# A change to a kernel

A Trainium2 kernel in Tile. Each change is traced through the code before it is run; then its result is given, and at the end why.

## The inputs

From the reference program:

~~~python
D_MODEL = 2048
BATCH = 1
SEQ = 256
DEPTH = 1
DEC_BATCH = 8
DEC_SEQ = 4
PAST_LEN = 2048
PAGE_SIZE = 128
D_MIX = D_MODEL
D_CONV = D_MIX // 2
N_CONV_HEADS = 4
D_POOL = D_MIX - D_CONV
N_POOL_GROUPS = 4
POOL_GROUP_W = D_POOL // N_POOL_GROUPS
POOL_WINDOWS = (2, 4, 8, 16)
POOL_MAX = 16
CONV_W = 31
D_FF = 4 * D_MODEL
D_IN = 2 * D_CONV + D_POOL
EPS = 1e-6
kernel_name = "hymba_style_conformer_conv_multiscale_pool_decoder_step"
_drawn_inputs = setup_inputs
def setup_inputs(seed: int = 0) -> dict:
    key = jax.random.key(seed)
    ks = jax.random.split(key, 20)
    n = jax.random.normal
    f32 = jnp.float32
    return {
        "x_prompt": n(ks[0], (BATCH, SEQ, D_MODEL), f32),
        "x_sample": n(ks[1], (DEC_BATCH, DEC_SEQ, D_MODEL), f32),
        "state_conv": 0.5 * n(ks[2], (DEPTH, DEC_BATCH, CONV_W - 1, D_CONV), f32),
        "state_pool": n(ks[3], (DEPTH, DEC_BATCH, POOL_MAX - 1, D_POOL), f32),
        "norm1_g": 1.0 + 0.02 * n(ks[4], (DEPTH, D_MODEL), f32),
        "w_in": n(ks[5], (DEPTH, D_MODEL, D_IN), f32) * D_MODEL ** -0.5,
        "b_in": 0.02 * n(ks[6], (DEPTH, D_IN), f32),
        "conv_w": n(ks[7], (DEPTH, CONV_W, D_CONV), f32) * CONV_W ** -0.5,
        "conv_b": 0.02 * n(ks[8], (DEPTH, D_CONV), f32),
        "ln_g": 1.0 + 0.02 * n(ks[9], (DEPTH, D_CONV), f32),
        "ln_b": 0.02 * n(ks[10], (DEPTH, D_CONV), f32),
        "pool_w": n(ks[11], (DEPTH, N_POOL_GROUPS, POOL_GROUP_W, POOL_GROUP_W), f32) * POOL_GROUP_W ** -0.5,
        "pool_scale": 1.0 + 0.1 * n(ks[12], (DEPTH, D_POOL), f32),
        "w_out": n(ks[13], (DEPTH, D_MIX, D_MODEL), f32) * D_MIX ** -0.5,
        "norm2_g": 1.0 + 0.02 * n(ks[14], (DEPTH, D_MODEL), f32),
        "w_ff1": n(ks[15], (DEPTH, D_MODEL, D_FF), f32) * D_MODEL ** -0.5,
        "w_ff2": n(ks[16], (DEPTH, D_FF, D_MODEL), f32) * D_FF ** -0.5,
        "norm_f": 1.0 + 0.02 * n(ks[17], (D_MODEL,), f32),
    }
def setup_inputs(seed=0):
    import zlib
    import numpy as np
    out = dict(_drawn_inputs(seed))
    spreads = {}
    factors = {'conv_b': 3.792, 'ln_g': 6.448, 'ln_b': 7.948, 'norm2_g': 3.435, 'norm_f': 2.812}
    for name, (base, spread) in spreads.items():
        noise = np.random.default_rng([zlib.crc32(name.encode()), seed]).standard_normal(out[name].shape)
        drawn = base * np.exp(spread * noise) if base else spread * noise
        out[name] = __import__('jax').numpy.asarray(drawn.astype(out[name].dtype))
    for name, factor in factors.items():
        out[name] = (out[name] * factor).astype(out[name].dtype)
    return out
~~~

## The kernel

This version passes the check below.

~~~python
from contextlib import ExitStack, contextmanager
import concourse.bass as bass
import concourse.tile as tile
from concourse import mybir
from concourse._compat import with_exitstack
from concourse.masks import make_identity
F32 = mybir.dt.float32
F32R = mybir.dt.float32r
AF = mybir.ActivationFunctionType
ALU = mybir.AluOpType
AX = mybir.AxisListType
PSUM = bass.MemoryType.PSUM
P = 128
D = 2048
SEQ = 256
NB, NS = 8, 4
T = SEQ + NB * NS
TB = T // 3
DC = DP = 1024
DFF = 8192
CW = 31
CH = CW - 1
PH = 15
EPS = 1e-6
KT = D // P
N8 = DC // P
WINDOWS = (2, 4, 8, 16)
FCH = 2048
US = CH + NS
UO = CH + SEQ
UL = UO + NB * US
ZS = PH + NS
ZO = PH + SEQ
ZL = ZO + NB * ZS
LATER = 1000000
VEC = (("norm1_g", 16), ("b_in", 24), ("conv_b", 8), ("ln_g", 8), ("ln_b", 8), ("pool_scale", 8), ("norm2_g", 16), ("norm_f", 16))
OFF, NV = {}, 0
for _k, _n in VEC:
    OFF[_k] = NV
    NV += _n
CWO = NV
NV += N8 * CW
@with_exitstack
def trunk_kernel(ctx: ExitStack, tc: tile.TileContext, io):
    nc = tc.nc
    const = ctx.enter_context(tc.tile_pool(name="const", bufs=1))
    rowp = ctx.enter_context(tc.tile_pool(name="rowp", bufs=4))
    wraw = ctx.enter_context(tc.tile_pool(name="wraw", bufs=3))
    wspl = ctx.enter_context(tc.tile_pool(name="wspl", bufs=4))
    actp = ctx.enter_context(tc.tile_pool(name="actp", bufs=64))
    tmpp = ctx.enter_context(tc.tile_pool(name="tmpp", bufs=8))
    prdp = ctx.enter_context(tc.tile_pool(name="prdp", bufs=2))
    acc = ctx.enter_context(tc.tile_pool(name="acc", bufs=4, space=PSUM))
    cvp = ctx.enter_context(tc.tile_pool(name="cvp", bufs=2, space=PSUM))
    msp = ctx.enter_context(tc.tile_pool(name="msp", bufs=2, space=PSUM))
    seen = {}
    def nm(s):
        seen[s] = seen.get(s, 0) + 1
        return f"{s}{seen[s]}"
    @contextmanager
    def later(by=LATER):
        tc.cur_priority += by
        yield
        tc.cur_priority -= by
    def row(name):
        return rowp.tile([P, T], F32, name=nm(name), tag="row")
    def act(name, dt=F32R):
        return actp.tile([P, T], dt, name=nm(name), tag="act")
    def tmp(name, n=T):
        return tmpp.tile([P, n], F32, name=nm(name), tag="tmp", padded_shape=[P, ZL])
    def ms(name, n=512):
        return msp.tile([P, n], F32, name=nm(name), tag="ms", padded_shape=[P, 512])
    def f32(t):
        return t[:].bitcast(F32)
    def samples(ap, n):
        return ap.rearrange("p (b t) -> p b t", t=n)
    vec = const.tile([P, NV], F32, name="vec")
    xT = const.tile([P, KT, T], F32, name="xT")
    u_all = const.tile([P, N8, UL], F32, name="u_all")
    z_all = const.tile([P, N8, ZL], F32, name="z_all")
    def v(key, j):
        return vec[:, OFF[key] + j : OFF[key] + j + 1]
    def load(src):
        raw = wraw.tile([P, 8, 256], F32, name=nm("wr"), tag="wr")
        nc.sync.dma_start(raw, src)
        return raw
    w_in = io["w_in"][0].rearrange("(k p) n -> p k n", p=P)
    def pair_src(i, k0, n):
        return w_in[:, k0 : k0 + n, 0 : 2 * DC].rearrange("p k (s c q) -> p k s c q", s=2, q=P)[:, :, :, i, :]
    def load_pair(i, kb, pieces=1, between=()):
        raw = wraw.tile([P, 8, 2, P], F32, name=nm("wr"), tag="wr")
        n = 8 // pieces
        for a in range(pieces):
            for s in range(2):
                nc.sync.dma_start(raw[:, a * n : (a + 1) * n, s, :], pair_src(i, 8 * kb + a * n, n)[:, :, s, :])
            if a < len(between):
                between[a]()
        return raw[:].rearrange("p k s q -> p k (s q)")
    nc.sync.dma_start(vec, io["vec"])
    def load_x(q):
        nc.sync.dma_start(xT[:, 4 * q : 4 * q + 4, :], io["xT"][:, 4 * q : 4 * q + 4, :])
    load_x(0)
    raw0 = load_pair(0, 0, 2, (lambda: load_x(1), lambda: load_x(2)))
    raw1 = load_pair(0, 1, 2, (lambda: load_x(3),))
    ident = const.tile([TB, TB], F32, name="ident")
    make_identity(nc, ident)
    ones = const.tile([P, P], F32, name="ones")
    nc.vector.memset(ones, 1.0)
    rcnt = const.tile([P, PH], F32, name="rcnt")
    for t in range(PH):
        nc.gpsimd.memset(rcnt[:, t : t + 1], 1.0 / (t + 1))
    nc.gpsimd.memset(u_all[:, :, 0:CH], 0.0)
    nc.gpsimd.memset(z_all[:, :, 0:PH], 0.0)
    def rsqrt_rows(total, scale):
        pt = ms("pt", 3)
        for j in range(3):
            nc.tensor.matmul(pt[:TB, j : j + 1], total[:, j * TB : (j + 1) * TB], ones[:, 0:1], start=True, stop=True)
        s = [const.tile([TB, 3], F32, name=nm("st")) for _ in range(4)]
        nc.vector.tensor_scalar(s[0], pt[:TB, 0:3], scale, EPS, op0=ALU.mult, op1=ALU.add)
        nc.scalar.activation(s[1], s[0], AF.Sqrt)
        nc.vector.reciprocal(s[2], s[1])
        nc.vector.tensor_tensor(s[3], s[2], s[2], op=ALU.mult)
        nc.vector.scalar_tensor_tensor(out=s[3], in0=s[3], scalar=-0.5, in1=s[0], op0=ALU.mult, op1=ALU.mult)
        nc.vector.scalar_tensor_tensor(out=s[2], in0=s[3], scalar=1.5, in1=s[2], op0=ALU.add, op1=ALU.mult)
        dg = tmp("dg")
        for j in range(3):
            nc.vector.tensor_scalar(dg[:TB, j * TB : (j + 1) * TB], ident, s[2][:, j : j + 1], None, op0=ALU.mult)
        pr = ms("pr")
        nc.tensor.matmul(pr[:, :T], ones[:TB, :], dg[:TB, :], start=True, stop=True)
        return pr
    turn = {"n": 0}
    def split(raw, share=0):
        parts = []
        for h in range(2):
            hi = wspl.tile([P, 4, 256], F32R, name=nm("whi"), tag="whi")
            lo = wspl.tile([P, 4, 256], F32R, name=nm("wlo"), tag="wlo")
            src = raw[:, 4 * h : 4 * h + 4, :]
            nc.scalar.copy(hi, src)
            turn["n"] += share
            if turn["n"] >= 8:
                turn["n"] -= 8
                eng = nc.gpsimd
            else:
                eng = nc.vector
            eng.tensor_tensor(lo, src, f32(hi), op=ALU.subtract)
            parts.append((hi, lo))
        def get(k, m):
            hi, lo = parts[k // 4]
            return hi[:, k % 4, m * P : (m + 1) * P], lo[:, k % 4, m * P : (m + 1) * P]
        return get
    def gemm(banks, gets, rhs, m_outer=False):
        n = len(rhs)
        order = [(k, m) for k in range(n) for m in range(len(banks))]
        if m_outer:
            order.sort(key=lambda km: km[1])
        for k, m in order:
            (xh, xl), b = rhs[k], banks[m][:, :T]
            wh, wl = gets[k // 8](k % 8, m)
            nc.tensor.matmul(b, wh, xh, start=k == 0, stop=False)
            nc.tensor.matmul(b, wh, xl, start=False, stop=False)
            nc.tensor.matmul(b, wl, xh, start=False, stop=k == n - 1)
    def bank2():
        return [acc.tile([P, 512], F32, name=nm("ac"), tag="ac") for _ in range(2)]
    hx = []
    for k in range(KT):
        hh, hl = act("hh"), act("hl")
        nc.scalar.activation(hh, xT[:, k, :], AF.Copy, scale=v("norm1_g", k))
        nc.vector.scalar_tensor_tensor(out=hl, in0=xT[:, k, :], scalar=v("norm1_g", k), in1=f32(hh), op0=ALU.mult, op1=ALU.subtract)
        hx.append((hh, hl))
    SH = 3
    gets0 = [split(raw0, SH), split(raw1, SH)]
    ssx = row("ssx")
    sq4 = prdp.tile([P, 2, T], F32, name=nm("sq4"), tag="prd", padded_shape=[P, 2, 496])
    for q in range(8):
        if q == 0:
            nc.gpsimd.tensor_tensor(sq4, xT[:, 0:2, :], xT[:, 0:2, :], op=ALU.mult)
        else:
            sq = prdp.tile([P, 2, T], F32, name=nm("sqx"), tag="prd", padded_shape=[P, 2, 496])
            nc.scalar.activation(sq, xT[:, 2 * q : 2 * q + 2, :], AF.Square)
            nc.gpsimd.tensor_tensor(sq4, sq4, sq, op=ALU.add)
    nc.gpsimd.tensor_tensor(ssx, sq4[:, 0, :], sq4[:, 1, :], op=ALU.add)
    rb = row("rb")
    cs = []
    sum_c = row("sum_c")
    for i in range(N8):
        gets = gets0 if i == 0 else [split(load_pair(i, kb), SH) for kb in range(2)]
        if i == 0:
            nc.sync.dma_start(u_all[:, :, UO:UL], io["hist_c"])
        if i == 4:
            nc.sync.dma_start(z_all[:, :, ZO:ZL], io["hist_p"])
        bk = bank2()
        gemm(bk, gets, hx)
        if i == 0:
            nc.scalar.copy(rb, rsqrt_rows(ssx, 1.0 / D)[:, :T])
        up = u_all[:, i, 0:UO]
        us = samples(u_all[:, i, UO:UL], US)
        ta, tg = tmp("ta"), tmp("tg")
        nc.vector.tensor_tensor(tg, bk[1][:, :T], rb, op=ALU.mult)
        nc.vector.tensor_tensor(ta, bk[0][:, :T], rb, op=ALU.mult)
        nc.scalar.activation(tg, tg, AF.Sigmoid, bias=v("b_in", 8 + i))
        for out, a, b in ((up[:, CH:UO], ta[:, :SEQ], tg[:, :SEQ]), (us[:, :, CH:US], samples(ta[:, SEQ:T], NS), samples(tg[:, SEQ:T], NS))):
            nc.vector.scalar_tensor_tensor(out=out, in0=a, scalar=v("b_in", i), in1=b, op0=ALU.add, op1=ALU.mult)
        c = act("c", F32)
        with later():
            pc = cvp.tile([P, SEQ], F32, name=nm("pc"), tag="cv", padded_shape=[P, 512])
            cwv = vec[:, CWO + i * CW : CWO + (i + 1) * CW]
            nc.vector.tensor_scalar(pc, up[:, 0:SEQ], cwv[:, 0:1], v("conv_b", i), op0=ALU.mult, op1=ALU.add)
            for w in range(1, CW):
                dst = pc if w < CW - 1 else c[:, 0:SEQ]
                nc.vector.scalar_tensor_tensor(out=dst, in0=up[:, w : w + SEQ], scalar=cwv[:, w : w + 1], in1=pc, op0=ALU.mult, op1=ALU.add)
            prd = prdp.tile([P, NB, NS, CW], F32, name=nm("prd"), tag="prd", padded_shape=[P, NB, NS, CW])
            for t in range(NS):
                nc.gpsimd.tensor_tensor(prd[:, :, t, :], us[:, :, t : t + CW], cwv[:, None, :].to_broadcast([P, NB, CW]), op=ALU.mult)
            cso = c[:, SEQ:T]
            nc.vector.tensor_reduce(samples(cso, NS), prd, axis=AX.X, op=ALU.add)
            nc.scalar.activation(cso, cso, AF.Identity, bias=v("conv_b", i))
            if i == 0:
                nc.gpsimd.tensor_copy(sum_c, c)
            else:
                nc.gpsimd.tensor_tensor(sum_c, sum_c, c, op=ALU.add)
        cs.append(c)
    with later(2 * LATER):
        nc.gpsimd.dma_start(io["u_out"], u_all[:, :, UO - CH : UL])
    order = (3, 2, 1, 0)
    dd = {}
    for g in order:
        gets = []
        for kb in range(2):
            c0 = 2 * DC + g * 256
            gets.append(split(load(w_in[:, 8 * kb : 8 * kb + 8, c0 : c0 + 256]), SH))
        bk = bank2()
        gemm(bk, gets, hx)
        for m in range(2):
            i = 2 * g + m
            z = z_all[:, i, :]
            zs = samples(z[:, ZO:ZL], ZS)
            tz = tmp("tz")
            nc.vector.tensor_tensor(tz, bk[m][:, :T], rb, op=ALU.mult)
            nc.scalar.activation(z[:, PH:ZO], tz[:, 0:SEQ], AF.Identity, bias=v("b_in", 16 + i))
            nc.scalar.activation(zs[:, :, PH:ZS], samples(tz[:, SEQ:T], NS), AF.Identity, bias=v("b_in", 16 + i))
            s, w = z, 1
            while w < WINDOWS[g]:
                s2 = tmp("s", ZL)
                nc.gpsimd.tensor_tensor(s2[:, 2 * w - 1 :], s[:, 2 * w - 1 :], s[:, w - 1 : ZL - w], op=ALU.add)
                s, w = s2, 2 * w
            d = tmp("d")
            ss = samples(s[:, ZO:ZL], ZS)
            nc.vector.scalar_tensor_tensor(out=d[:, 0:SEQ], in0=s[:, PH:ZO], scalar=1.0 / w, in1=z[:, PH:ZO], op0=ALU.mult, op1=ALU.subtract)
            nc.vector.scalar_tensor_tensor(
                out=samples(d[:, SEQ:T], NS), in0=ss[:, :, PH:], scalar=1.0 / w, in1=zs[:, :, PH:], op0=ALU.mult, op1=ALU.subtract
            )
            e = tmp("e", PH)
            nc.gpsimd.tensor_tensor(e[:, 0 : w - 1], s[:, PH : PH + w - 1], rcnt[:, 0 : w - 1], op=ALU.mult)
            nc.gpsimd.tensor_tensor(d[:, 0 : w - 1], e[:, 0 : w - 1], z[:, PH : PH + w - 1], op=ALU.subtract)
            dh, dl = act("dh"), act("dl")
            nc.scalar.copy(dh, d)
            nc.vector.tensor_tensor(dl, d, f32(dh), op=ALU.subtract)
            dd[i] = (dh, dl)
    with later(2 * LATER):
        nc.gpsimd.dma_start(io["z_out"], z_all[:, :, ZO - PH : ZL])
    getp = split(load(io["pool_w"][0].rearrange("g (k p) e -> p (g k) e", p=P)), SH)
    mixp = {}
    for g in order:
        bk = bank2()
        gemm(bk, [lambda k, m, g=g: getp(2 * g + k, m)], [dd[2 * g], dd[2 * g + 1]])
        for m in range(2):
            i = 2 * g + m
            mh, ml = act("ph"), act("pl")
            nc.scalar.activation(mh, bk[m][:, :T], AF.Copy, scale=v("pool_scale", i))
            nc.vector.scalar_tensor_tensor(out=ml, in0=bk[m][:, :T], scalar=v("pool_scale", i), in1=f32(mh), op0=ALU.mult, op1=ALU.subtract)
            mixp[i] = (mh, ml)
    w_out = io["w_out"][0].rearrange("(k p) n -> p k n", p=P)
    korder = [2 * g + m for g in order for m in range(2)]
    for g in range(8):
        get = split(load(w_out[:, 8:16, g * 256 : (g + 1) * 256]), SH)
        bk = bank2()
        gemm(bk, [lambda k, m, get=get: get(korder[k], m)], [mixp[k] for k in korder])
        for m in range(2):
            nc.vector.tensor_tensor(xT[:, 2 * g + m, :], xT[:, 2 * g + m, :], bk[m][:, :T], op=ALU.add)
    pmean = ms("pmean")
    nc.tensor.matmul(pmean[:, :T], ones, sum_c, start=True, stop=True)
    mean = row("mean")
    nc.scalar.mul(mean, pmean[:, :T], 1.0 / DC)
    ssc = row("ssc")
    for i in range(N8):
        nc.vector.tensor_tensor(cs[i], cs[i], mean, op=ALU.subtract)
        if i == 0:
            nc.scalar.activation(ssc, cs[i], AF.Square)
        else:
            q = tmp("q")
            nc.scalar.activation(q, cs[i], AF.Square)
            nc.vector.tensor_tensor(ssc, ssc, q, op=ALU.add)
    rl = rsqrt_rows(ssc, 1.0 / DC)
    mixc = []
    for i in range(N8):
        n = tmp("n")
        nc.vector.tensor_tensor(n, cs[i], rl[:, :T], op=ALU.mult)
        mh, ml = act("mh"), act("ml")
        cc = tmp("cc")
        nc.scalar.activation(cc, n, AF.Silu, bias=v("ln_b", i), scale=v("ln_g", i))
        nc.scalar.copy(mh, cc)
        nc.gpsimd.tensor_tensor(ml, cc, f32(mh), op=ALU.subtract)
        mixc.append((mh, ml))
    x1 = []
    ss2 = row("ss2")
    for g in range(8):
        get = split(load(w_out[:, 0:8, g * 256 : (g + 1) * 256]))
        bk = bank2()
        gemm(bk, [get], mixc)
        for m in range(2):
            k = 2 * g + m
            xk = xT[:, k, :]
            nc.vector.tensor_tensor(xk, xk, bk[m][:, :T], op=ALU.add)
            ah, al = act("ah"), act("al")
            nc.scalar.activation(ah, xk, AF.Copy, scale=v("norm2_g", k))
            nc.vector.scalar_tensor_tensor(out=al, in0=xk, scalar=v("norm2_g", k), in1=f32(ah), op0=ALU.mult, op1=ALU.subtract)
            x1.append((ah, al))
            if k == 0:
                nc.scalar.activation(ss2, xk, AF.Square)
            else:
                q = tmp("q")
                nc.scalar.activation(q, xk, AF.Square)
                nc.gpsimd.tensor_tensor(ss2, ss2, q, op=ALU.add)
    r2 = row("r2")
    w1 = io["w_ff1"][0].rearrange("(k p) n -> p k n", p=P)
    w2 = io["w_ff2"][0].rearrange("(k p) n -> p k n", p=P)
    ssf = row("ssf")
    for ch in range(DFF // FCH):
        fx = []
        for g in range(FCH // 256):
            c0 = ch * FCH + g * 256
            gets = [split(load(w1[:, 8 * kb : 8 * kb + 8, c0 : c0 + 256])) for kb in range(2)]
            bk = bank2()
            gemm(bk, gets, x1)
            if ch == 0 and g == 0:
                nc.scalar.copy(r2, rsqrt_rows(ss2, 1.0 / D)[:, :T])
            for m in range(2):
                t = tmp("t")
                nc.vector.scalar_tensor_tensor(out=t, in0=bk[m][:, :T], scalar=0.0, in1=r2, op0=ALU.max, op1=ALU.mult)
                f = tmp("f")
                nc.scalar.activation(f, t, AF.Square)
                fh, fl = act("fh"), act("fl")
                nc.scalar.copy(fh, f)
                nc.vector.tensor_tensor(fl, f, f32(fh), op=ALU.subtract)
                fx.append((fh, fl))
        last = ch == DFF // FCH - 1
        for g in range(8):
            k0 = ch * KT
            gets = [split(load(w2[:, k0 + 8 * kb : k0 + 8 * kb + 8, g * 256 : (g + 1) * 256])) for kb in range(2)]
            bk = bank2()
            gemm(bk, gets, fx, m_outer=last and g == 7)
            for m in range(2):
                k = 2 * g + m
                xk = xT[:, k, :]
                nc.vector.tensor_tensor(xk, xk, bk[m][:, :T], op=ALU.add)
                if last:
                    if k == 0:
                        nc.scalar.activation(ssf, xk, AF.Square)
                    else:
                        q = tmp("q")
                        nc.scalar.activation(q, xk, AF.Square)
                        nc.vector.tensor_tensor(ssf, ssf, q, op=ALU.add)
                    nc.scalar.activation(xk, xk, AF.Copy, scale=v("norm_f", k))
    rf = rsqrt_rows(ssf, 1.0 / D)
    for k0, n in ((0, 2), (2, 4), (6, 4), (10, 4), (14, 2)):
        xk = xT[:, k0 : k0 + n, :]
        nc.vector.tensor_tensor(xk, xk, rf[:, None, :T].to_broadcast([P, n, T]), op=ALU.mult)
        nc.sync.dma_start(io["yT"][:, k0 : k0 + n, :], xk)
def kernel(**inputs):
    import numpy as np
    import concourse.bacc as _bacc
    import concourse.tile as _tile
    from concourse import mybir as _mybir
    from concourse.bass_utils import run_bass_kernel_spmd as _run
    a = {k: np.asarray(x) for k, x in inputs.items()}
    def cols(x):
        return x.reshape(-1, P).T
    def history(x, room):
        h = x.shape[1]
        x = np.pad(x, ((0, 0), (0, NS), (0, 0))).reshape(NB, room, N8, P)
        return x.transpose(3, 2, 0, 1).reshape(P, N8, NB * room)
    conv_w = a["conv_w"][0].reshape(CW, N8, P).transpose(2, 1, 0).reshape(P, N8 * CW)
    x = np.concatenate([a["x_prompt"].reshape(SEQ, D), a["x_sample"].reshape(NB * NS, D)])
    arrays = {
        "vec": np.concatenate([cols(a[k].reshape(-1)) for k, _ in VEC] + [conv_w], axis=1),
        "xT": x.T.reshape(KT, P, T).transpose(1, 0, 2),
        "hist_c": history(a["state_conv"][0], US),
        "hist_p": history(a["state_pool"][0], ZS),
        **{k: a[k] for k in ("w_in", "pool_w", "w_out", "w_ff1", "w_ff2")},
    }
    arrays = {f"in_{k}": np.ascontiguousarray(x) for k, x in arrays.items()}
    outs = {"yT": (P, KT, T), "u_out": (P, N8, UL - UO + CH), "z_out": (P, N8, ZL - ZO + PH)}
    nc = _bacc.Bacc("TRN2", target_bir_lowering=False, num_devices=1)
    io = {k[3:]: nc.dram_tensor(k, x.shape, _mybir.dt.from_np(x.dtype), kind="ExternalInput").ap() for k, x in arrays.items()}
    for k, shape in outs.items():
        io[k] = nc.dram_tensor(f"out_{k}", shape, F32, kind="ExternalOutput").ap()
    with _tile.TileContext(nc) as tc:
        trunk_kernel(tc, io)
    r = _run(nc, [arrays], core_ids=[0]).results[0]
    y = r["out_yT"].transpose(1, 0, 2).reshape(D, T).T
    def state(x, h):
        x = x.transpose(2, 1, 0).reshape(-1, N8 * P)
        return x[None, None, :h], x[h:].reshape(1, NB, h + NS, N8 * P)[:, :, NS:]
    cp, cs = state(r["out_u_out"], CH)
    pp, ps = state(r["out_z_out"], PH)
    return tuple(np.ascontiguousarray(o) for o in (y[:SEQ].reshape(1, SEQ, D), y[SEQ:].reshape(NB, NS, D), cp, pp, cs, ps))
~~~

## The check

Each version is built for the chip and then run in the instruction-level simulator with its race detector on. The run must end, and the outputs must be finite and agree with the reference within bounds. A version can fail by a data race, a semaphore race, a deadlock, NaN or inf, wrong values, a read of memory that it has not written, or a refusal by the build. The simulator fills memory that was never written with NaN and refuses most reads of bytes that still belong to an earlier tile. Tile gives a tile its slot at its first write; tiles of one tag take their slots in the order in which the code first writes them, while other ready work may be reordered; a deadlock over slots is found when the kernel is built.

## Change 1, to the kernel above

~~~diff
--- before.py
+++ after.py
@@ -47,7 +47,7 @@
     rowp = ctx.enter_context(tc.tile_pool(name="rowp", bufs=4))
     wraw = ctx.enter_context(tc.tile_pool(name="wraw", bufs=3))
     wspl = ctx.enter_context(tc.tile_pool(name="wspl", bufs=4))
-    actp = ctx.enter_context(tc.tile_pool(name="actp", bufs=64))
+    actp = ctx.enter_context(tc.tile_pool(name="actp", bufs=56))
     tmpp = ctx.enter_context(tc.tile_pool(name="tmpp", bufs=8))
     prdp = ctx.enter_context(tc.tile_pool(name="prdp", bufs=2))
     acc = ctx.enter_context(tc.tile_pool(name="acc", bufs=4, space=PSUM))
@@ -64,8 +64,8 @@
         tc.cur_priority -= by
     def row(name):
         return rowp.tile([P, T], F32, name=nm(name), tag="row")
-    def act(name, dt=F32R):
-        return actp.tile([P, T], dt, name=nm(name), tag="act")
+    def act(name):
+        return actp.tile([P, T], F32R, name=nm(name), tag="act")
     def tmp(name, n=T):
         return tmpp.tile([P, n], F32, name=nm(name), tag="tmp", padded_shape=[P, ZL])
     def ms(name, n=512):
@@ -78,6 +78,7 @@
     xT = const.tile([P, KT, T], F32, name="xT")
     u_all = const.tile([P, N8, UL], F32, name="u_all")
     z_all = const.tile([P, N8, ZL], F32, name="z_all")
+    c_all = const.tile([P, N8, T], F32, name="c_all")
     def v(key, j):
         return vec[:, OFF[key] + j : OFF[key] + j + 1]
     def load(src):
@@ -167,7 +168,7 @@
         nc.scalar.activation(hh, xT[:, k, :], AF.Copy, scale=v("norm1_g", k))
         nc.vector.scalar_tensor_tensor(out=hl, in0=xT[:, k, :], scalar=v("norm1_g", k), in1=f32(hh), op0=ALU.mult, op1=ALU.subtract)
         hx.append((hh, hl))
-    SH = 3
+    SH = 5
     gets0 = [split(raw0, SH), split(raw1, SH)]
     ssx = row("ssx")
     sq4 = prdp.tile([P, 2, T], F32, name=nm("sq4"), tag="prd", padded_shape=[P, 2, 496])
@@ -200,7 +201,7 @@
         nc.scalar.activation(tg, tg, AF.Sigmoid, bias=v("b_in", 8 + i))
         for out, a, b in ((up[:, CH:UO], ta[:, :SEQ], tg[:, :SEQ]), (us[:, :, CH:US], samples(ta[:, SEQ:T], NS), samples(tg[:, SEQ:T], NS))):
             nc.vector.scalar_tensor_tensor(out=out, in0=a, scalar=v("b_in", i), in1=b, op0=ALU.add, op1=ALU.mult)
-        c = act("c", F32)
+        c = c_all[:, i, :]
         with later():
             pc = cvp.tile([P, SEQ], F32, name=nm("pc"), tag="cv", padded_shape=[P, 512])
             cwv = vec[:, CWO + i * CW : CWO + (i + 1) * CW]
~~~

### Trace

1. The diff, hunk by hunk.
   - `actp` goes from `bufs=64` to `bufs=56`; tag `act`, slots of [P, 288] 4-byte elements.
   - `act(name)` loses `dt` and always makes F32R tiles.
   - A new `c_all` [P, 8, 288] F32 is added in `const`.
   - `SH` goes from 3 to 5: how often `split` sends the `lo` subtraction to `nc.gpsimd`.
   - `c` becomes the view `c_all[:, i, :]` instead of a tile of tag `act`.

2. Space. One act slot is 288 x 4 = 1152 bytes, so eight fewer free 9216 bytes. `c_all` takes 8 x 288 x 4 = 9216 bytes per partition. The net is zero, so the total equals that of the kernel that fits.

3. The signature of `act`. The only call that passed a dtype was `act("c", F32)`, and the diff removes it. The remaining calls (`hh`, `hl`, `dh`, `dl`, `ph`, `pl`, `mh`, `ml`, `ah`, `al`, `fh`, `fl`) pass a name only. Nothing dangles.

4. Does `c_all` hold written bytes before each read? For every i, `c[:, 0:SEQ]` is written at w = 30 by `dst = pc if w < CW - 1 else c[:, 0:SEQ]`, and `cso = c[:, SEQ:T]` by `tensor_reduce`. Together these cover columns 0..287. Afterwards `sum_c` reads the whole row, and later `nc.vector.tensor_tensor(cs[i], cs[i], mean, ...)` rewrites it in place. Row i occupies its own 1152 bytes, and Tile orders accesses by overlap within the tensor. This closes for i = 0, 4 and 7 alike.

5. `SH = 5`. `turn["n"]` runs 5, 10→2 (gpsimd), 7, 12→4 (gpsimd), 9→1 (gpsimd), 6, 11→3 (gpsimd), 8→0 (gpsimd): five in eight. The operands `lo`, `src` and `f32(hi)` all lie in SBUF, while the Trainium skill's PSUM page bars GpSimd only from PSUM. Calls without a share add 0, so they go to vector unless the counter is already at 8, which the subtraction prevents. The subtraction itself is unchanged, so values hold.

6. Slots of `act`, first half. `hx` writes 16 pairs = 32 tiles, live until the last pool-projection `gemm(bk, gets, hx)`. `dd` adds 8 pairs = 16, making 48 of 56. `mixp` can take 8 more and then gets slots as `hx` is released, which does not depend on `mixp`. This part makes progress with 56.

7. Middle. `mixc` is 16 tiles, and `mixp` (16) ends with the first `w_out` loop. `x1` is 16 pairs = 32 tiles, written while the 16 of `mixc` remain readable: 48 of 56. `mixc` is released after the g = 7 GEMM. Again enough.

8. Feed-forward. `FCH // 256` = 8 trips with 2 values of m, each making `fh` and `fl`: 32 tiles in `fx` per chunk. `x1` is read by `gemm(bk, gets, x1)` in every one of `DFF // FCH` = 4 chunks, so its 32 slots stay held through the w1 GEMMs of ch = 3. Are 56 slots enough? The demand is 32 + 32 = 64, which is exactly the old count; `c` was already dead by this point in the old version, so moving it saves nothing here.

9. Run ch = 0. With `x1` holding 32, 24 slots are left. Trips g = 0..5 write 4 tiles each: 24. Trip g = 6, m = 0 needs a slot for `fh`, the 25th. Candidates for release:
   - An `x1` tile: its last reader is a w1 GEMM of ch = 3, which follows in code order and in slot order behind this chunk's `fx`.
   - An `fx` tile: its readers are the w2 GEMMs `gemm(bk, gets, fx, ...)`, for g = 0..7. The last of them accumulates over all n = 16 entries of `fx` into the same banks, including entries 12..15, which have no slot yet. Release waits for all accessors of the tile, and with 4 banks of tag `ac` the g = 7 GEMM can start only after earlier w2 GEMMs have finished, entry 15 included, so no early `fx` tile is freed before entry 15 exists.

   So the `fh` at g = 6 waits on a release that itself waits on that `fh`.

10. Could reordering break the cycle? Tiles of one tag are first written in code order, so ch = 1..3 tiles cannot go ahead. The ch = 3 w1 GEMMs need `bk` banks of tag `ac`, whose order also runs through the blocked w2 GEMMs; and even if they ran, their weights and banks come after this chunk's in tag order. `mixc`, `mixp`, `dd` and `hx` are all released already and are counted as free. Nothing else uses tag `act`.

11. Weighing. Space, operands, the view `c_all` and the new share all close. The slot count for `x1` plus one chunk of `fx` needs 64 and the pool has 56, on every schedule. The cycle concerns slots, so the build should meet it before anything is simulated. The forecast is a deadlock at the 25th `fx` tile of the first chunk.

Verdict before the run: it deadlocks (chance of passing: 2 in 100).

### Result

The version deadlocked.

~~~text
DeadlockException: Deadlock detected!
Tile fh13_4469 (needed by I-4471, InstTensorCopy from kernel.py::344) is waiting for a slot of tag 'act' of pool 'actp' (bufs=56); all of that tag's slots are held by ah10_3285, ah11_3353, ah12_3361, ah13_3429, ah14_3437, ah15_3505, ah16_3513, ah1_2975, ah2_2981, ah3_3049, ah4_3057, ah5_3125, ah6_3133, ah7_3201, ah8_3209, ah9_3277, al10_3286, al11_3354, al12_3362, al13_3430, al14_3438, al15_3506, al16_3514, al1_2976, al2_2982, al3_3050, al4_3058, al5_3126, al6_3134, al7_3202, al8_3210, al9_3278, fh10_4209, fh11_4335, fh12_4343, fh1_3665, fh2_3673, fh3_3799, fh4_3807, fh5_3933, fh6_3941, fh7_40 [cut]
Tile ac85_4875 (needed by I-4877, InstMatmult from kernel.py::160) is waiting for a slot of tag 'ac' of pool 'acc' (bufs=4); all of that tag's slots are held by ac81_4635, ac82_4636, ac83_4755, ac84_4756.
Tile whi125_4867 (needed by I-4869, InstTensorCopy from kernel.py::139) is waiting for a slot of tag 'whi' of pool 'wspl' (bufs=4); all of that tag's slots are held by whi118_4631, whi122_4751, whi123_4857, whi124_4861.
Tile wr66_5095 (needed by I-5096, InstDMACopy from kernel.py::86) is waiting for a slot of tag 'wr' of pool 'wraw' (bufs=3); all of that tag's slots are held by wr63_4865, wr64_4975, wr65_4985.
If the tiles on a line above must be live at the same time, raise bufs= for their tag or give some of them another tag.
  line 398, in kernel: with _tile.TileContext(nc) as tc:
~~~

## Trying a fix

Step 9 found this fault: `fh13_4469` is its 25th `fx` tile at g = 6, m = 0, against `bufs=56`. The listed `ah` and `al` tiles are its 32 `x1` holders; the `fh` list is cut. Halving `FCH` lowers the demand within the unchanged space, keeping `c_all`.

~~~diff
--- before.py
+++ after.py
@@ -26,5 +26,5 @@
 N8 = DC // P
 WINDOWS = (2, 4, 8, 16)
-FCH = 2048
+FCH = 1024
 US = CH + NS
 UO = CH + SEQ
@@ -347,6 +347,6 @@
         last = ch == DFF // FCH - 1
         for g in range(8):
-            k0 = ch * KT
-            gets = [split(load(w2[:, k0 + 8 * kb : k0 + 8 * kb + 8, g * 256 : (g + 1) * 256])) for kb in range(2)]
+            k0 = ch * (FCH // P)
+            gets = [split(load(w2[:, k0 + 8 * kb : k0 + 8 * kb + 8, g * 256 : (g + 1) * 256])) for kb in range(FCH // (8 * P))]
             bk = bank2()
             gemm(bk, gets, fx, m_outer=last and g == 7)
~~~

Each chunk now makes 4 x 2 x 2 = 16 `fx` tiles, so 32 + 16 = 48 of 56 slots suffice; the next chunk may take 8 more and then waits for finished w2 GEMMs. Eight chunks with `k0 = 8 * ch` cover all 64 row blocks of `w2`, and one `get` serves k = 0..7. SBUF space is unchanged. The added risks are fp32 rounding from twice as many additions into `xT` and a fault hidden by the deadlock; both look small. Chance of passing: 94 in 100.

The patched version passed the check.

The pass confirms that 56 slots suffice when each chunk makes 16 `fx` tiles; that rounding stays within bounds is shown in the simulator, as the patched version was not run on a chip. The patch cures the fault and keeps every line of the change. It gives up PSUM accumulation over 16 entries per w2 GEMM for 8, so `xT` takes twice the feed-forward additions.

## Why change 1 failed

The rule is that a tag needs as many slots as it has tiles live together at its peak. Here that peak is `x1` beside one chunk of `fx`, because a chunk's w2 GEMMs read the whole `fx` and later w1 GEMMs still read `x1`. In the first kernel `bufs=64` met this demand exactly. The build stops at this shortage, before any run.

On a chip. The build stops while the instructions are being ordered, so no program exists and nothing reaches a chip.

The trace in hindsight. The forecast was right. Step 9 decided it, with step 8 giving the count, and step 10's check that reordering cannot help agrees with the printed bank holders. The findings of steps 4 and 5, that the view `c_all` and `SH = 5` are harmless, agree with the patched version, which keeps both and passed. Steps 6 and 7, which found 56 slots enough before the feed-forward part, agree with it too.

To carry over. When a change lowers `bufs` because one kind of tile left the tag, count the tiles live together at the tag's peak in every phase, since the tiles moved out may already be dead at that peak.
